# A change to a kernel

A Trainium2 kernel in Tile. Each change is traced through the code before it is run; then its result is given, and at the end why.

## The inputs

From the reference program:

~~~python
D_MODEL = 1024
BATCH = 1
SEQ = 256
DEPTH = 2
D_FF = ((8 * D_MODEL // 3 + 127) // 128) * 128
FFN_HALF = 0.5
N_SUB = 3
ML_HEADS = 4
ML_QK = D_MODEL // 2
ML_V = D_MODEL
ML_DK = ML_QK // ML_HEADS
ML_DV = ML_V // ML_HEADS
ML_CHUNK = 64
ML_IN = 2 * ML_QK + 2 * ML_V + 2 * ML_HEADS
MB_EXPAND = 2
MB_DI = MB_EXPAND * D_MODEL
MB_HEADDIM = 64
MB_HEADS = MB_DI // MB_HEADDIM
MB_GROUPS = 4
MB_HPG = MB_HEADS // MB_GROUPS
MB_STATE = 128
MB_CONV = 4
MB_CHUNK = 128
MB_CONV_DIM = MB_DI + 2 * MB_GROUPS * MB_STATE
MB_IN = 2 * MB_DI + 2 * MB_GROUPS * MB_STATE + MB_HEADS
N_MLSTM_LAYERS = (DEPTH + 1) // 2
N_MAMBA_LAYERS = DEPTH // 2
EPS = 1e-6
DEPTH_2 = 1
N_HEADS = 8
HEAD_DIM = 128
ATTN_WIDTH = N_HEADS * HEAD_DIM
CONV_WIDTH = 1024
CONV_K = 3
MOBA_BLOCK = 256
MOBA_TOPK = 3
Q_CHUNK = 8
N_BUCKETS = 32
MAX_DISTANCE = 128
IN_COLS = sum(IN_WIDTHS)
IN_OFFSETS = tuple(int(o) for o in np.cumsum(IN_WIDTHS)[:-1])
_drawn_inputs = setup_inputs
def setup_inputs(seed=0):
    out = dict(first_inputs(seed))
    for name, value in second_inputs(seed + 1).items():
        if name != "x":
            out[name + "_2"] = value
    return out
def setup_inputs(seed=0):
    import zlib
    import numpy as np
    out = dict(_drawn_inputs(seed))
    spreads = {}
    factors = {'mb_conv_b': 8.0, 'mb_D': 2.84, 'norm_g_2': 4.108, 'rel_bias_2': 14.412}
    for name, (base, spread) in spreads.items():
        noise = np.random.default_rng([zlib.crc32(name.encode()), seed]).standard_normal(out[name].shape)
        drawn = base * np.exp(spread * noise) if base else spread * noise
        out[name] = __import__('jax').numpy.asarray(drawn.astype(out[name].dtype))
    for name, factor in factors.items():
        out[name] = (out[name] * factor).astype(out[name].dtype)
    return out
~~~

## The kernel

This version passes the check below. Parts that the changes do not touch are left out, as marked.

~~~python
import math
from contextlib import ExitStack
import numpy as np
import concourse.bass as bass
import concourse.tile as tile
from concourse import mybir
from concourse._compat import with_exitstack
F32 = mybir.dt.float32
F32R = mybir.dt.float32r
AF = mybir.ActivationFunctionType
OP = mybir.AluOpType
PSUM = bass.MemoryType.PSUM
D = 1024
S = 256
KT = D // 128
D_FF = 2816
EPS = 1e-6
RAW_BUFS = 5
HL_BUFS = 6
AHEAD = 4
def bcast(row, n):
    return bass.AP(tensor=row.tensor, offset=row.offset, ap=[[0, 128], [1, n]])
class Stream:
    def __init__(self, nc, raw_pool, hl_pool):
        self.nc, self.raw_pool, self.hl_pool = nc, raw_pool, hl_pool
        self.pattern, self.turn = ("AV",), 0
        self.entries = []
        self.dma = self.cur = self.cur_unit = 0
        self.n_split = self.taken = self.freed = self.units = 0
        self.raws, self.hl, self.free_set = {}, {}, set()
    def add_w(self, src, a, b):
        n = a * b // 1024
        self.entries.append(("w", n, src, a, b))
        self.units += n
    def add_ada(self, src, a, b, info):
        self.entries.append(("ada", info, src, a, b))
    def add_call(self, fn):
        self.entries.append(("call", fn, None, 0, 0))
    def pump_dma(self):
        while self.dma < len(self.entries) and self.dma < self.cur + RAW_BUFS:
            kind, _, src, a, b = self.entries[self.dma]
            if kind != "call":
                raw = self.raw_pool.tile([128, 2048], F32, name="raw")
                self.nc.sync.dma_start(raw[:, :a * b].rearrange("p (a b) -> p a b", a=a), src)
                self.raws[self.dma] = raw
            self.dma += 1
    def step(self):
        if self.cur >= len(self.entries):
            return False
        kind, what, _, a, b = self.entries[self.cur]
        nc = self.nc
        self.pump_dma()
        if kind == "call":
            self.cur += 1
            what()
            return True
        raw = self.raws[self.cur]
        if kind == "ada":
            what[0](what, raw[:, :a * b].rearrange("p (a b) -> p a b", a=a))
            self.next_entry()
            return True
        if self.n_split - HL_BUFS >= self.freed:
            return False
        au = a // what
        hi = self.hl_pool.tile([128, 1024], F32R, name="hi")
        lo = self.hl_pool.tile([128, 1024], F32R, name="lo")
        cc = slice(1024 * self.cur_unit, 1024 * (self.cur_unit + 1))
        who = self.pattern[self.turn % len(self.pattern)]
        self.turn += 1
        if who[0] == "A":
            nc.scalar.copy(hi, raw[:, cc])
        else:
            nc.vector.tensor_copy(hi, raw[:, cc])
        (nc.vector if who[1] == "V" else nc.gpsimd).tensor_sub(lo, raw[:, cc], hi)
        self.hl[self.n_split] = tuple(t.rearrange("p (a b) -> p a b", a=au) for t in (hi, lo))
        self.n_split += 1
        self.cur_unit += 1
        if self.cur_unit == what:
            self.cur_unit = 0
            self.next_entry()
        return True
    def next_entry(self):
        self.raws.pop(self.cur)
        self.cur += 1
        self.pump_dma()
    def ahead(self, n=AHEAD):
        while self.n_split < self.taken + n:
            if not self.step():
                break
    def take(self, n=1):
        u = self.taken
        self.taken += n
        return list(range(u, u + n))
    def get(self, u):
        while self.n_split <= u:
            assert self.step(), (u, self.n_split, self.freed)
        return self.hl[u]
    def done(self, u):
        self.hl.pop(u)
        self.free_set.add(u)
        while self.freed in self.free_set:
            self.free_set.remove(self.freed)
            self.freed += 1
@with_exitstack
def tile_blocks(ctx: ExitStack, tc, x, c, ada_w, ada_b, norm_pre, norm_post, ffn_w1, ffn_w3, ffn_w2,
                ml_w_in, ml_b_gate, ml_norm_w, ml_w_out, mb_w_in, mb_conv_w, mb_conv_b, mb_dt_bias,
                mb_A_log, mb_D, mb_norm_w, mb_w_out, c_2, norm_g_2, w_ada_2, b_ada_2, w_in_2, conv_w_2,
                w_o_attn_2, w_o_conv_2, w_out_2, rel_bias_2, final_g_2, consts, out, sub0=0, n_sub=7):
    nc = tc.nc
    V, A, P, T = nc.vector, nc.scalar, nc.gpsimd, nc.tensor
    AX = mybir.AxisListType.X
    cst = ctx.enter_context(tc.tile_pool(name="cst", bufs=1))
    raw_pool = ctx.enter_context(tc.tile_pool(name="raw", bufs=RAW_BUFS))
    hl_pool = ctx.enter_context(tc.tile_pool(name="hl", bufs=HL_BUFS))
    top = ctx.enter_context(tc.tile_pool(name="top", bufs=3))
    small = ctx.enter_context(tc.tile_pool(name="small", bufs=4))
    psum = ctx.enter_context(tc.tile_pool(name="psum", bufs=4, space=PSUM))
    ctx.enter_context(tc.manual_schedule())
    mod_ctx = ExitStack()
    mod = mod_ctx.enter_context(tc.tile_pool(name="mod", bufs=1))
    acc = mod.tile([128, 3 * D], F32, name="acc")
    X = cst.tile([128, 2, D], F32, name="X")
    XH = cst.tile([128, KT, S], F32R, name="XH")
    XL = cst.tile([128, KT, S], F32R, name="XL")
    cC = cst.tile([128, 416], F32, name="cC")
    ident, tri, negm = cC[:, 0:128], cC[:, 128:256], cC[:, 256:384]
    ones = cst.tile([128, 128], F32, name="ones")
    eps = cst.tile([128, 1], F32, name="eps")
    colT = cst.tile([128, 120], F32, name="colT")
    nwT = colT[:, 104:120]
    convT = cst.tile([128, 120], F32, name="convT")
    isel = cst.tile([128, 32], F32R, name="isel")
    cs = cst.tile([128, 16], F32, name="cs")
    junk = cst.tile([128, 512], mybir.dt.bfloat16, name="junk")
    def pa(shape):
        return psum.tile(shape, F32, name="pa")
    def scr_tile():
        return top.tile([128, D], F32, name="scr")
    bg, queue = [], []
    def later(k, fn):
        queue.append([k, fn])
    def run():
        for e in list(queue):
            e[0] -= 1
            if e[0] <= 0:
                queue.remove(e)
                e[1]()
        if bg:
            try:
                next(bg[0])
            except StopIteration:
                bg.pop(0)
    def flush():
        while queue:
            queue.pop(0)[1]()
    def finish(gen=None):
        flush()
        while bg and (gen is None or gen in bg):
            run()
        flush()
    def mac(info, raw):
        _, n, k0, col, width = info
        assert owner[0] == n
        for kk in range(raw.shape[1]):
            k = k0 + kk + (8 if n == 6 else 0)
            for h in range(0, width, 1024):
                dst = acc[:, col + h:col + h + 1024]
                V.scalar_tensor_tensor(dst, raw[:, kk, h:h + 1024], cs[:, k:k + 1], dst, op0=OP.mult, op1=OP.add)
    st = Stream(nc, raw_pool, hl_pool)
    def ada_src(n):
        if n < 6:
            i, s = divmod(n, 3)
            return ada_w[i][:, s * 3 * D:(s + 1) * 3 * D], ada_b[i:i + 1, s * 3 * D:(s + 1) * 3 * D]
        return w_ada_2[0], b_ada_2[0:1, :]
    def ada_entries(n):
        w, _ = ada_src(n)
        o = [(w[k * 128:(k + 1) * 128, 0:2 * D].rearrange("(k p) n -> p k n", p=128), 1, 2 * D,
              (mac, n, k, 0, 2 * D)) for k in range(KT)]
        o += [(w[k * 128:(k + 2) * 128, 2 * D:3 * D].rearrange("(k p) n -> p k n", p=128), 2, D,
               (mac, n, k, 2 * D, D)) for k in range(0, KT, 2)]
        return o
    owner = [None]
    def acc_init(n):
        if n < n_sub:
            owner[0] = n
            P.memset(acc, 0.0)
            nc.sync.dma_start(acc[0:1, :], ada_src(n)[1])
    Gs, ABs = {}, {}
    def ada_cols(n):
        p = pa([128, 512])
        for j in range(16):
            T.matmul(p[:, j:j + 96], acc[:, j * 128:(j + 1) * 128], ones[:, 0:96], start=True, stop=True)
        g = colT[:, 16 + 8 * n:24 + 8 * n] if n < 6 else colT[:, 64:72]
        AB = ABs[n] = cst.tile([128, 16], F32, name="AB", bufs=2)
        V.scalar_tensor_tensor(AB[:, 0:8], p[:, 8:16], 1.0, g, op0=OP.add, op1=OP.mult)
        V.tensor_copy(AB[:, 8:16], p[:, 0:8])
    def ada_gate(n):
        G = Gs[n] = cst.tile([128, D], F32, name="G", bufs=2)
        if n < 6:
            nc.sync.dma_start(G, bcast(norm_post[n // 3, n % 3], D))
        for h in range(2):
            p = pa([128, 512])
            T.matmul(p, ones, acc[:, 2 * D + h * 512:2 * D + (h + 1) * 512], start=True, stop=True)
            gs = G[:, h * 512:(h + 1) * 512]
            if n < 6:
                V.scalar_tensor_tensor(gs, p, 1.0 if n % 3 == 1 else 0.5, gs, op0=OP.mult, op1=OP.mult)
            else:
                A.copy(gs, p)
    def reduce_mod(n):
        ada_cols(n)
        ada_gate(n)
        acc_init(n + 1)
    def rows(w, k0, nk, c0, n):
        return w[k0 * 128:(k0 + nk) * 128, c0:c0 + n].rearrange("(k p) n -> p k n", p=128), nk, n
    def grp(w, c0, n):
        if n == 512:
            return [rows(w, 0, 4, c0, 512), rows(w, 4, 4, c0, 512)]
        return [rows(w, 0, 8, c0, n)]
    def plan_ffn(i, j):
        w1, w3, w2 = ffn_w1[i, j], ffn_w3[i, j], ffn_w2[i, j]
        ps = []
        for g in range(6):
            n = 512 if g < 5 else 256
            ps += grp(w1, g * 512, n) + grp(w3, g * 512, n)
            if g:
                ps += [rows(w2, 4 * (g - 1) + 2 * h, 2, 0, D) for h in range(2)]
        return ps + [rows(w2, 20, 2, 0, D)]
    def plan_ml():
        w = ml_w_in[0]
        ps = grp(w, 1024, 512) + grp(w, 1536, 512) + grp(w, 2952, 128)
        for c0 in (0, 512, 2048, 2560):
            ps += grp(w, c0, 512)
        return ps + [rows(ml_w_out[0], 2 * k, 2, 0, D) for k in range(4)]
    def plan_mb():
        w, wo = mb_w_in[0], mb_w_out[0]
        z = lambda g: grp(w, 512 * g, 512)
        o = lambda g: [rows(wo, 4 * g + 2 * h, 2, 0, D) for h in range(2)]
        ps = z(0) + grp(w, 5024, 128) + grp(w, 4096, 512) + grp(w, 4608, 512)
        for g in range(4):
            ps += grp(w, 2048 + 512 * g, 512)
        return ps + z(1) + z(2) + z(3) + o(0) + o(1) + o(2) + o(3)
    def plan_hy():
        w = w_in_2[0]
        c = lambda i, j: grp(w, 1024 * i + 512 * j, 512)
        ps = c(2, 0) + c(2, 1) + c(0, 0) + c(1, 0) + c(0, 1) + c(1, 1)
        for j in range(2):
            ps += c(5, j) + c(6, j) + c(4, j) + c(7, j)
        ps += c(3, 0) + c(3, 1)
        for j in range(2):
            ps += c(8, j) + grp(w_o_attn_2[0], 512 * j, 512) + c(9, j) + grp(w_o_conv_2[0], 512 * j, 512)
        return ps + [rows(w_out_2[0], 2 * k, 2, 0, D) for k in range(4)]
    plans = [lambda: plan_ffn(0, 0), plan_ml, lambda: plan_ffn(0, 1), lambda: plan_ffn(1, 0),
             plan_mb, lambda: plan_ffn(1, 1), plan_hy]
    subs = {n: plans[n]() for n in range(sub0, n_sub)}
    e0 = ada_entries(sub0)
    for e in e0[:8]:
        st.add_ada(*e)
    extra, base = {}, 0
    for n in range(sub0, n_sub):
        ln = len(subs[n])
        if n == sub0:
            for q in range(4):
                extra.setdefault(4 + 2 * q, []).append(e0[8 + q])
            def gate_0():
                ada_gate(sub0)
                acc_init(sub0 + 1)
            extra.setdefault(13, []).append(gate_0)
        if n + 1 < n_sub:
            lo, hi = (13 if n == sub0 else 2), ln - 6
            at = np.linspace(lo, hi, 12)
            if n == 4:
                at = list(range(14, 26))
            for q, e in zip(at, ada_entries(n + 1)):
                extra.setdefault(base + int(q), []).append(e)
            extra.setdefault(base + ln - 4, []).append(lambda n=n: reduce_mod(n + 1))
        base += ln
    at = 0
    for n in range(sub0, n_sub):
        for p in subs[n]:
            st.add_w(*p)
            for e in extra.get(at, []):
                if callable(e):
                    st.add_call(e)
                else:
                    st.add_ada(*e)
            at += 1
    nc.sync.dma_start(X, x[0].rearrange("(t p) d -> p t d", p=128))
    with tc.tile_pool(name="rowc", bufs=1) as rc:
        crow = rc.tile([120, 128], F32, name="crow")
        crow2 = rc.tile([120, 128], F32, name="crow2")
        def load_rows(t, r0, src):
            n = math.prod(src.shape) // 128
            nc.scalar.dma_start(t[r0:r0 + n, :], bass.AP(tensor=src.tensor, offset=src.offset,
                                                         ap=[[128, n], [1, 128]]))
        for r0, src in ((0, c), (8, c_2), (16, norm_pre), (64, norm_g_2), (72, conv_w_2), (96, ml_norm_w), (104, mb_norm_w)):
            load_rows(crow, r0, src)
        nc.scalar.dma_start(cC, consts[:, 0:416])
        for r0, src in ((0, mb_conv_w), (96, mb_conv_b)):
            load_rows(crow2, r0, src)
        acc_init(sub0)
        V.memset(ones, 1.0)
        V.memset(eps, EPS)
        pc = pa([128, 512])
        T.transpose(pc[:, :120], crow, ident[:120, :120])
        T.transpose(pc[:, 128:248], crow2, ident[:120, :120])
        V.tensor_copy(colT, pc[:, :120])
        V.tensor_copy(convT, pc[:, 128:248])
        V.tensor_copy(isel, cC[:, 384:416])
        A.activation(cs, colT[:, 0:16], AF.Silu)
    def table(func):
        t = small.tile([128, 1], F32, name="tbl", bufs=1)
        A.activation(t, ones[:, 0:1], func)
    def rstd(ss, scale):
        A.activation(ss[:, 1:2], ss[:, 0:1], AF.Sqrt, scale=scale, bias=eps)
        V.reciprocal(ss[:, 1:2], ss[:, 1:2])
    halves = (slice(0, 512), slice(512, 1024))
    def rms(srcs, between=None):
        ss = small.tile([128, 4], F32, name="ss")
        for h in range(2):
            A.activation(junk, srcs[h], AF.Square, accum_out=ss[:, h:h + 1])
            if between is not None:
                between(h)
        V.tensor_add(ss[:, 2:3], ss[:, 0:1], ss[:, 1:2])
        rstd(ss[:, 2:4], 1.0 / D)
        return ss[:, 3:4]
    def post(tok, py, n):
        yg = scr_tile()
        def mul(h):
            hh = halves[1 - h]
            V.tensor_mul(yg[:, hh], py[1 - h], Gs[n][:, hh])
        r = rms(py, mul)
        for hh in halves:
            V.scalar_tensor_tensor(X[:, tok, hh], yg[:, hh], r, X[:, tok, hh], op0=OP.mult, op1=OP.add)
    def pre_scale(tok):
        xn = scr_tile()
        r = rms([X[:, tok, hh] for hh in halves])
        for hh in halves:
            V.tensor_scalar(xn[:, hh], X[:, tok, hh], r, None, op0=OP.mult)
        return xn
    def pre_tr(tok, xn, AB):
        hf = scr_tile()
        t0 = tok * 128
        ps = []
        for q in range(2):
            p = pa([128, 4, 128])
            ps.append(p)
            for k in range(4):
                kk = 4 * q + k
                T.transpose(p[:, k, :], xn[:, kk * 128:(kk + 1) * 128], ident)
        for k in range(4):
            for q in range(2):
                kk = 4 * q + k
                o, a, b = hf[:, kk * 128:(kk + 1) * 128], AB[:, kk:kk + 1], AB[:, 8 + kk:9 + kk]
                if q == 0:
                    A.activation(o, ps[q][:, k, :], AF.Identity, scale=a, bias=b)
                else:
                    V.tensor_scalar(o, ps[q][:, k, :], a, b, op0=OP.mult, op1=OP.add)
        for q in range(2):
            h = hf[:, halves[q]].rearrange("p (k t) -> p k t", k=4)
            kk = slice(4 * q, 4 * q + 4)
            o = XH[:, kk, t0:t0 + 128]
            if q == 0:
                V.tensor_copy(o, h)
            else:
                A.copy(o, h)
            V.tensor_sub(XL[:, kk, t0:t0 + 128], h, o)
    class Tail:
        def __init__(self, n):
            self.n, self.xn = n, {}
        def begin(self):
            table(AF.Sqrt)
            st.pattern = ("AP",)
        def y(self, tok, py):
            post(tok, py, self.n)
            if self.n + 1 < n_sub:
                self.xn[tok] = pre_scale(tok)
                if tok:
                    table(AF.Silu)
        def first(self):
            if self.n + 1 < n_sub:
                pre_tr(0, self.xn[0], ABs[self.n + 1])
        def second(self):
            pre_tr(1, self.xn[1], ABs[self.n + 1])
            st.pattern = ("AV",)
    def proj_t(n, xh, xl, evac):
        ps, nct, kk = {}, n // 128, 0
        while kk < KT:
            u, = st.take()
            hi, lo = st.get(u)
            nk = hi.shape[1]
            for ct in range(nct):
                if kk == 0:
                    ps[ct] = pa([128, S])
                cc = slice(ct * 128, (ct + 1) * 128)
                for k in range(nk):
                    x1, x2 = xh[:, kk + k], xl[:, kk + k]
                    last = kk + k == KT - 1
                    T.matmul(ps[ct], hi[:, k, cc], x1, start=(kk + k == 0), stop=False)
                    T.matmul(ps[ct], hi[:, k, cc], x2, start=False, stop=False)
                    T.matmul(ps[ct], lo[:, k, cc], x1, start=False, stop=last)
                if kk + nk == KT:
                    evac(ct, ps[ct])
                if ct + 1 == nct:
                    st.done(u)
                if nct == 1 or ct == nct // 2 - 1 or ct + 1 == nct:
                    st.ahead()
                    run()
            kk += nk
    def unit_b(hi, lo, xh, xl, k0, ps, tok):
        nk = hi.shape[1]
        tt = slice(tok * 128, (tok + 1) * 128)
        for k in range(nk):
            kk = k0 + k
            T.matmul(ps, xh[:, kk, tt], hi[:, k], start=(kk == 0), stop=False)
            T.matmul(ps, xh[:, kk, tt], lo[:, k], start=False, stop=False)
            T.matmul(ps, xl[:, kk, tt], hi[:, k], start=False, stop=(kk == KT - 1))
    def group_b(xh, xl, evac, between=None):
        us = st.take(4)
        if between is not None:
            for tok in range(2):
                ps = pa([128, 512])
                for i, u in enumerate(us):
                    hi, lo = st.get(u)
                    unit_b(hi, lo, xh, xl, 2 * i, ps, tok)
                    if tok:
                        st.done(u)
                    if tok or i > 1:
                        st.ahead()
                evac(tok, ps)
                if tok == 0:
                    between()
            return
        ps = [pa([128, 512]) for _ in range(2)]
        for i, u in enumerate(us):
            hi, lo = st.get(u)
            for tok in range(2):
                unit_b(hi, lo, xh, xl, 2 * i, ps[tok], tok)
                if i == 3:
                    evac(tok, ps[tok])
                if tok:
                    st.done(u)
                st.ahead()
                run()
    def unit_wide(u, gh, gl, k, py, tok, first, last):
        hi, lo = st.get(u)
        tt = slice(tok * 128, (tok + 1) * 128)
        for a, b, f, l in ((gh, hi, first, False), (gh, lo, False, False), (gl, hi, False, last)):
            for h in range(2):
                hh = slice(h * 512, (h + 1) * 512)
                T.matmul(py[tok][h], a[:, k, tt], b[:, 0, hh], start=f, stop=l)
    def wide(n, gh, gl, py, first):
        for k, u in enumerate(st.take(n)):
            for tok in range(2):
                unit_wide(u, gh, gl, k, py, tok, first and k == 0, False)
                if tok:
                    st.done(u)
                st.ahead()
                run()
    def wide_end(parts, py, tail):
        finish()
        us = [(u, gh, gl, k) for gh, gl, ks in parts for k, u in zip(ks, st.take(len(ks)))]
        tail.begin()
        for tok in range(2):
            for i, (u, gh, gl, k) in enumerate(us):
                if tok and i == 3:
                    tail.first()
                unit_wide(u, gh, gl, k, py, tok, False, i == len(us) - 1)
                if tok:
                    st.done(u)
                    st.ahead()
            tail.y(tok, py[tok])
    def y_pool(es):
        pool = es.enter_context(tc.tile_pool(name="psy", bufs=4, space=PSUM))
        return lambda: pool.tile([128, 512], F32, name="py")
    def transpose_split(src, gh, gl, p):
        for k in range(4):
            T.transpose(p[:, k], src[:, 128 * k:128 * k + 128], ident)
        A.copy(gh, p)
        V.tensor_sub(gl, p, gh)
    def split_later(g, gh, gl, k=1):
        later(k, lambda: A.copy(gh, g))
        later(k + 1, lambda: P.tensor_sub(gl, g, gh))
    def ffn(tail, between):
        with ExitStack() as es:
            work = es.enter_context(tc.tile_pool(name="ffn", bufs=2))
            py_tile = y_pool(es)
            py, prev = {}, None
            for g in range(6):
                n = 512 if g < 5 else 256
                sil = work.tile([128, 4, S], F32, name="sil")
                gf = work.tile([128, 4, S], F32, name="gf")
                gh = work.tile([128, 4, S], F32R, name="gh")
                gl = work.tile([128, 4, S], F32R, name="gl")
                if g == 0:
                    flat = lambda t: t.rearrange("p (t c) s -> p t (c s)", t=2)
                    sb, gb = flat(sil), flat(gf)
                    group_b(XH, XL, lambda tok, p: A.activation(sb[:, tok], p, AF.Silu), between)
                    group_b(XH, XL, lambda tok, p: V.tensor_mul(gb[:, tok], p, sb[:, tok]))
                    def transposes(gb, gh, gl):
                        yield
                        for tok in range(2):
                            p = py_tile().rearrange("p (k t) -> p k t", k=4)
                            tt = slice(128 * tok, 128 * tok + 128)
                            transpose_split(gb[:, tok], gh[:, :, tt], gl[:, :, tt], p)
                            yield
                    bg.append(transposes(gb, gh, gl))
                else:
                    def e1(ct, p):
                        A.activation(sil[:, ct], p, AF.Silu)
                    def e3(ct, p):
                        V.tensor_mul(gf[:, ct], p, sil[:, ct])
                        split_later(gf[:, ct], gh[:, ct], gl[:, ct])
                    proj_t(n, XH, XL, e1)
                    proj_t(n, XH, XL, e3)
                    if g == 1:
                        finish()
                        py = {t: [py_tile(), py_tile()] for t in range(2)}
                    if g < 5:
                        wide(4, *prev, py, g == 1)
                    else:
                        wide(2, *prev, py, False)
                        wide_end([(*prev, (2, 3)), (gh, gl, (0, 1))], py, tail)
                prev = (gh, gl)
    def log1p_exp(dst, e, shape):
        z = small.tile(shape, F32, name="lz", bufs=1)
        z2 = small.tile(shape, F32, name="lz2", bufs=1)
        V.tensor_scalar(z, e, 2.0, None, op0=OP.add)
        V.reciprocal(z, z)
        V.tensor_mul(z, z, e)
        V.tensor_mul(z2, z, z)
        V.tensor_scalar(dst, z2, 1.0 / 17.0, None, op0=OP.mult)
        for k in range(15, 1, -2):
            V.scalar_tensor_tensor(dst, dst, 1.0 / k, z2, op0=OP.add, op1=OP.mult)
        V.scalar_tensor_tensor(dst, dst, 1.0, z, op0=OP.add, op1=OP.mult)
        V.tensor_scalar(dst, dst, 2.0, None, op0=OP.mult)
    def mlstm(tail, between):
        with ExitStack() as es:
            wk = es.enter_context(tc.tile_pool(name="ml", bufs=1))
            py_tile = y_pool(es)
            NUM = wk.tile([128, 2, 4, 260], F32, name="NUM")
            SO = wk.tile([128, 2, D], F32, name="SO")
            bgt = wk.tile([128, 8], F32, name="bgt")
            FL = wk.tile([128, 2, 4], F32, name="FL")
            gh = wk.tile([128, KT, S], F32R, name="gh")
            gl = wk.tile([128, KT, S], F32R, name="gl")
            ready = set()
            nc.sync.dma_start(bgt, bcast(ml_b_gate[0], 8))
            with tc.tile_pool(name="mlc", bufs=1) as wc:
                V1 = wc.tile([128, 2, 4, 260], F32, name="V1")
                Q = wc.tile([128, 4, S], F32, name="Q")
                K = wc.tile([128, 4, S], F32, name="K")
                gT = wc.tile([128, S], F32, name="gT")
                P.memset(V1[:, :, :, 256:257], 1.0)
                for g in range(2):
                    group_b(XH, XL, lambda tok, p: A.copy(V1[:, tok, 2 * g:2 * g + 2, 0:256],
                                                          p.rearrange("p (h d) -> p h d", h=2)),
                            between if g == 0 else None)
                proj_t(128, XH, XL, lambda ct, p: A.copy(gT, p))
                def core():
                    t4 = lambda name: wc.tile([128, 2, 4], F32, name=name)
                    gt = wc.tile([128, 2, 8], F32, name="gt")
                    lf, tn, B, u, M = (t4(n) for n in ("lf", "tn", "B", "u", "M"))
                    r = wc.tile([128, 4], F32, name="r")
# ... lines 564 to 584 left out
                    def bc_rows(v):
                        ps = [py_tile().rearrange("p (h t) -> p h t", h=4) for _ in range(2)]
                        for t in range(2):
                            for h in range(4):
                                T.matmul(ps[t][:, h], v[:, t, h:h + 1].to_broadcast([128, 128]), ident,
                                         start=True, stop=True)
                        return ps
# ... lines 592 to 623 left out
                    yield
                    while "qk" not in ready:
                        yield
                    ps = {}
# ... lines 628 to 648 left out
                def norm(hp, tiles):
                    hs = slice(2 * hp, 2 * hp + 2)
                    den = wk.tile([128, 4, 4], F32, name="den", bufs=2)
# ... lines 652 to 666 left out
                    V.tensor_mul(den[:, 3], den[:, 0], den[:, 2])
                    while ("o", hp) not in ready:
                        yield
                    for t in range(2):
# ... lines 671 to 691 left out
                    yield
                bg.append(core())
                proj_t(512, XH, XL, lambda ct, p: A.copy(Q[:, ct], p))
                proj_t(512, XH, XL, lambda ct, p: A.activation(K[:, ct], p, AF.Copy, scale=float(128 ** -0.5)))
                ready.add("qk")
                for g in range(2):
                    group_b(XH, XL, lambda tok, p: A.activation(SO[:, tok, halves[g]], p, AF.Sigmoid))
                    ready.add(("o", g))
                    if g == 0:
                        bg.append(norm(0, py_tile))
                finish()
            bg.append(norm(1, lambda: pa([128, 512])))
            py = {t: [py_tile(), py_tile()] for t in range(2)}
            wide(4, gh, gl, py, True)
            wide_end([(gh, gl, (4, 5, 6, 7))], py, tail)
    def mamba(tail, between):
        with ExitStack() as es:
            pm = es.enter_context(tc.tile_pool(name="mb", bufs=1))
            XS = pm.tile([128, 2, 2048], F32, name="XS")
            GM = pm.tile([128, 4, 2, 128], F32, name="GM")
            C1 = pm.tile([128, 4, 128], F32, name="C1")
            Bt = pm.tile([128, 4, 128], F32, name="Bt")
            R = pm.tile([128, S], F32R, name="R")
            bc = pm.tile([128, 3, 32], F32, name="bc")
            dt = pm.tile([128, 2, 32], F32, name="dt")
            a = pm.tile([128, 2, 32], F32, name="a")
            ws = pm.tile([128, 32], F32, name="ws")
            ea = pm.tile([128, 32], F32, name="ea")
# ... lines 720 to 723 left out
            def z_group(g, between=None):
                zs[g] = pm.tile([128, 2, 512], F32, name="zs", bufs=3)
                group_b(XH, XL, lambda tok, p: A.copy(zs[g][:, tok], p), between)
                ready.add(("z", g))
            z_group(0, between)
            ce = ExitStack()
            cpool = ce.enter_context(tc.tile_pool(name="psc", bufs=4, space=PSUM))
            def cp():
                return cpool.tile([128, 512], F32, name="cp")
            with tc.tile_pool(name="mbp", bufs=4) as pp, tc.tile_pool(name="mbq", bufs=1) as pq:
                BT = pq.tile([128, 4, S], F32, name="BT")
                CT = pq.tile([128, 4, S], F32, name="CT")
                dT = pq.tile([128, S], F32, name="dT")
                xc = {}
                def conv(ch, ct, p, dst):
                    pad = pp.tile([128, 259], F32, name="pad")
                    y = pp.tile([128, S], F32, name="cy")
# ... lines 741 to 745 left out
                    def taps():
                        for k in (2, 1, 0):
                            V.scalar_tensor_tensor(y, pad[:, k:k + 256], w(k), y, op0=OP.mult, op1=OP.add)
                    def last():
                        A.activation(dst, y, AF.Silu)
                        ready.add(("conv", ch))
                    later(2 + ct // 2, taps)
                    later(4 + ct // 2, last)
                def wait_conv(c0):
                    while any(("conv", c0 + i) not in ready for i in range(4)):
                        yield
                def dt_math():
                    tn = pq.tile([128, 2, 32], F32, name="tn")
                    da = pq.tile([128, 2, 64], F32, name="da")
                    sp = pq.tile([128, 2, 32], F32, name="sp")
                    rh = pq.tile([128, S], F32R, name="rh")
# ... lines 762 to 817 left out
                def x_tr(g):
                    yield from wait_conv(4 * g)
                    yield
                    for t in range(2):
                        p = cp().rearrange("p (c d) -> p c d", c=4)
                        for ct in range(4):
                            T.transpose(p[:, ct], xc[g][:, ct, chunk(t)], ident)
                        yield
                        A.copy(XS[:, t, 512 * g:512 * (g + 1)], p.rearrange("p c d -> p (c d)"))
                    ready.add(("x", g))
                proj_t(128, XH, XL, lambda ct, p: A.copy(dT, p))
                st.pattern = ("AV", "AP", "VV", "AP")
                bg.append(dt_math())
                proj_t(512, XH, XL, lambda ct, p: conv(16 + ct, ct, p, BT[:, ct]))
                proj_t(512, XH, XL, lambda ct, p: conv(20 + ct, ct, p, CT[:, ct]))
                bg.append(bc_math())
                for g in range(4):
                    xc[g] = scr_tile().rearrange("p (c t) -> p c t", c=4)
                    proj_t(512, XH, XL, lambda ct, p: conv(4 * g + ct, ct, p, xc[g][:, ct]))
                    bg.append(x_tr(g))
                st.pattern = ("AV",)
                z_group(1)
                finish()
            pc = es.enter_context(tc.tile_pool(name="mbc", bufs=1))
            xdt = pc.tile([128, 2, 512], F32, name="xdt")
# ... lines 843 to 845 left out
            def core(g, bank):
                hs = slice(8 * g, 8 * g + 8)
                yo = XS[:, :, 512 * g:512 * (g + 1)]
                W = scr_tile()
# ... lines 850 to 855 left out
                for s in range(9):
                    i = s - 1
                    if 0 <= i < 4:
                        if i % 2 == 0:
                            E2 = scr_tile()
                        E = Es[i] = E2[:, 512 * (i % 2):512 * (i % 2) + 512].rearrange("p (j t) -> p j t", j=2)
# ... lines 862 to 903 left out
                    yield
                gates.append(gating(g, bank))
            def gating(g, bank):
                yo = XS[:, :, 512 * g:512 * (g + 1)]
                while ("z", g) not in ready:
                    yield
                A.activation(zs[g], zs[g], AF.Silu)
# ... lines 911 to 913 left out
                ss = small.tile([128, 2, 2], F32, name="ssm")
# ... lines 915 to 922 left out
                gh = pc.tile([128, 4, S], F32R, name="gh", bufs=2)
                gl = pc.tile([128, 4, S], F32R, name="gl", bufs=2)
# ... lines 925 to 937 left out
            def both(gens):
                gens = list(gens)
                while gens or gates:
                    if gens:
                        try:
                            next(gens[0])
                        except StopIteration:
                            gens.pop(0)
                    if gates:
                        try:
                            next(gates[0])
                        except StopIteration:
                            gates.pop(0)
                    yield
            def until(test):
                while not test():
                    run()
            pab = lambda: pa([128, 512])
            bg.append(both([core(0, cp), core(1, cp)]))
            z_group(2)
            until(lambda: 0 in gcur)
# ... lines 959 to 962 left out
            py = {t: [py_tile(), py_tile()] for t in range(2)}
            bg.append(both([core(2, pab), core(3, pab)]))
            wide(4, *gcur[0], py, True)
            wide(4, *gcur[1], py, False)
            until(lambda: 2 in gcur)
            wide(4, *gcur[2], py, False)
            finish()
            wide_end([(*gcur[3], (0, 1, 2, 3))], py, tail)
    def hybrid(between):
        with ExitStack() as es:
            py_tile = y_pool(es)
            ph = es.enter_context(tc.tile_pool(name="hy", bufs=1))
            at = ph.tile([128, 8, S], F32, name="at")
            CH = ph.tile([128, 8, S], F32R, name="CH")
            CL = ph.tile([128, 8, S], F32R, name="CL")
            with tc.tile_pool(name="hya", bufs=1) as pq:
                TB = pq.tile([128, 8, S], F32, name="TB")
                VV = pq.tile([128, 2, D], F32, name="VV")
                Q = at
                K = pq.tile([128, 8, S], F32, name="K")
                nc.sync.dma_start(TB, bass.AP(tensor=rel_scr.tensor, offset=rel_scr.offset + 127,
                                              ap=[[8 * 384 - 1, 128], [384, 8], [1, S]]))
                for g in range(2):
                    group_b(XH, XL, lambda tok, p: A.copy(VV[:, tok, halves[g]], p), between if g == 0 else None)
                parts = (slice(0, 256), slice(256, 384))
                def head(h):
# ... lines 989 to 992 left out
                    L = pq.tile([128, 384], F32, name="L", bufs=3)
                    m = small.tile([128, 6], F32, name="mx")
# ... lines 995 to 1012 left out
                    PT = pq.tile([128, 384], F32, name="PT", bufs=2)
# ... lines 1014 to 1019 left out
                    yield
                    A.copy(at[:, h], p[:, 0:256])
                def attention():
                    live = []
                    for s in range(4 * 8 + 8):
                        if s % 4 == 0 and s < 32:
                            live.append(head(s // 4))
                        for g in list(live):
                            try:
                                next(g)
                            except StopIteration:
                                live.remove(g)
                        yield
                for j in range(2):
                    proj_t(512, XH, XL, lambda ct, p: A.activation(Q[:, 4 * j + ct], p, AF.Copy,
                                                                  scale=float(128 ** -0.5)))
                    proj_t(512, XH, XL, lambda ct, p: A.copy(K[:, 4 * j + ct], p))
                bg.append(attention())
                with tc.tile_pool(name="hyc", bufs=1) as pc:
                    u = pc.tile([128, 4, 258], F32, name="u")
                    y = pc.tile([128, 4, S], F32, name="y")
                    P.memset(u[:, :, 0:2], 0.0)
                    w = lambda k, ch: colT[:, 72 + 8 * k + ch:73 + 8 * k + ch]
                    for j in range(2):
                        def e_cc(ct, p):
                            A.copy(u[:, ct, 2:258], p)
                        def e_cx(ct, p):
                            ch = 4 * j + ct
                            V.tensor_mul(u[:, ct, 2:258], p, u[:, ct, 2:258])
                            def taps():
                                for k in (1, 0):
                                    V.scalar_tensor_tensor(y[:, ct], u[:, ct, k:k + 256], w(k, ch), y[:, ct],
                                                           op0=OP.mult, op1=OP.add)
                            later(1, lambda: A.activation(y[:, ct], u[:, ct, 2:258], AF.Copy, scale=w(2, ch)))
                            later(2, taps)
                        def e_cb(ct, p):
                            V.tensor_mul(y[:, ct], p, y[:, ct])
                        def e_gc(ct, p):
                            tmp = pc.tile([128, S], F32, name="tmp", bufs=4)
                            A.activation(tmp, p, AF.Silu)
                            later(1, lambda: P.tensor_mul(tmp, tmp, y[:, ct]))
                            split_later(tmp, CH[:, 4 * j + ct], CL[:, 4 * j + ct], 3)
# ... lines 1062 to 1064 left out
            po = es.enter_context(tc.tile_pool(name="hyo", bufs=1))
            AH = po.tile([128, 8, S], F32R, name="AH")
            AL = po.tile([128, 8, S], F32R, name="AL")
            MH = po.tile([128, 8, S], F32R, name="MH")
            ML = po.tile([128, 8, S], F32R, name="ML")
            fg = po.tile([128, D], F32, name="fg")
            nc.sync.dma_start(fg, bcast(final_g_2, D))
            for j in range(2):
                def e_ga(ct, p):
                    tmp = po.tile([128, S], F32, name="tmp", bufs=4)
                    k = 4 * j + ct
                    A.activation(tmp, p, AF.Silu)
                    later(1, lambda: P.tensor_mul(tmp, tmp, at[:, k]))
                    split_later(tmp, AH[:, k], AL[:, k], 3)
                proj_t(512, XH, XL, e_ga)
            for j in range(2):
                ym = po.tile([128, 4, S], F32, name="ym")
# ... lines 1082 to 1087 left out
                def e_yc(ct, p):
                    k = 4 * j + ct
                    V.tensor_mul(sc[:, ct], p, sc[:, ct])
                    later(1, lambda: P.tensor_add(ym[:, ct], ym[:, ct], sc[:, ct]))
                    split_later(ym[:, ct], MH[:, k], ML[:, k], 2)
                proj_t(512, CH, CL, e_yc)
            flush()
            class Last(Tail):
                def begin(self):
                    table(AF.Sqrt)
                def first(self):
                    pass
                def y(self, tok, py):
                    yg = scr_tile()
                    for h, hh in enumerate(halves):
                        V.tensor_mul(yg[:, hh], py[h], Gs[6][:, hh])
                        V.tensor_add(X[:, tok, hh], X[:, tok, hh], yg[:, hh])
                    r = rms([X[:, tok, hh] for hh in halves])
                    for hh in halves:
                        V.scalar_tensor_tensor(X[:, tok, hh], X[:, tok, hh], r, fg[:, hh], op0=OP.mult, op1=OP.mult)
                        nc.sync.dma_start(out[0, 128 * tok:128 * (tok + 1), hh], X[:, tok, hh])
# ... lines 1109 to 1111 left out
    rel_scr = nc.dram_tensor("rel_scr", [128, 8 * 384], F32).ap()
    def bias_table():
        with tc.tile_pool(name="rel", bufs=1) as wr:
            rel = wr.tile([128, 8], F32, name="rel")
            oh = wr.tile([128, 384], F32, name="oh")
            st8 = wr.tile([128, 8, 384], F32, name="st8")
# ... lines 1118 to 1125 left out
            nc.scalar.dma_start(rel_scr, st8.rearrange("p h j -> p (h j)"))
    st.pump_dma()
    prev = Tail(sub0 - 1)
    for t in range(2):
        prev.xn[t] = pre_scale(t)
    if n_sub > 6:
        bias_table()
    while st.cur < 8:
        st.step()
    ada_cols(sub0)
    prev.first()
    for n in range(sub0, n_sub):
        tail = Tail(n)
        if n == 1:
            mlstm(tail, prev.second)
        elif n == 4:
            mamba(tail, prev.second)
        elif n == 6:
            mod_ctx.close()
            hybrid(prev.second)
        else:
            ffn(tail, prev.second)
        prev = tail
    if n_sub < 7:
        mod_ctx.close()
# ... lines 1151 to 1164 left out
_INS = ['x', 'c', 'ada_w', 'ada_b', 'norm_pre', 'norm_post', 'ffn_w1', 'ffn_w3', 'ffn_w2', 'ml_w_in',
# ... lines 1166 to 1168 left out
_OUTS = [((1, 256, 1024), 'float32')]
def kernel(**inputs):
# ... lines 1171 to 1177 left out
    for name, a in [(n, inputs[n]) for n in _INS] + [("consts", constants())]:
        a = _np.ascontiguousarray(a)
        arrays[f"in_{name}_dram"] = a
        args.append(nc.dram_tensor(f"in_{name}_dram", a.shape, _mybir.dt.from_np(a.dtype), kind="ExternalInput").ap())
    for i, (shape, dtype) in enumerate(_OUTS):
        dt = _mybir.dt.from_np(_np.dtype(dtype))
        args.append(nc.dram_tensor(f"out_{i}_dram", shape, dt, kind="ExternalOutput").ap())
# ... lines 1185 to 1189 left out
~~~

## The check

Each version is built for the chip and then run in the instruction-level simulator with its race detector on. The run must end, and the outputs must be finite and agree with the reference within bounds. A version can fail by a data race, a semaphore race, a deadlock, NaN or inf, wrong values, a read of memory that it has not written, or a refusal by the build. The simulator fills memory that was never written with NaN and refuses most reads of bytes that still belong to an earlier tile. Tile gives a tile its slot at its first write; tiles of one tag take their slots in the order in which the code first writes them, while other ready work may be reordered; a deadlock over slots is found when the kernel is built.

## Change 1, to the kernel above

~~~diff
--- before.py
+++ after.py
@@ -266,13 +266,16 @@
                 acc_init(sub0 + 1)
             extra.setdefault(13, []).append(gate_0)
         if n + 1 < n_sub:
-            lo, hi = (13 if n == sub0 else 2), ln - 6
+            lo, hi, end = (13, 22, 24) if n == sub0 else (4, ln - 6, ln - 4)
             at = np.linspace(lo, hi, 12)
+            if n == 1 and sub0 == 0:
+                at = [-8, -7, -6, -5, -4, -3, 4, 5, 6, 8, 9, 10]
+                end = 12
             if n == 4:
-                at = list(range(14, 26))
+                at = range(14, 26)
             for q, e in zip(at, ada_entries(n + 1)):
                 extra.setdefault(base + int(q), []).append(e)
-            extra.setdefault(base + ln - 4, []).append(lambda n=n: reduce_mod(n + 1))
+            extra.setdefault(base + end, []).append(lambda n=n: reduce_mod(n + 1))
         base += ln
     at = 0
     for n in range(sub0, n_sub):
~~~

### Trace

1. The hunk, line by line.
 - `lo, hi, end = (13, 22, 24) if n == sub0 else (4, ln - 6, ln - 4)` moves the twelve ada entries and the reduce call of the first sub-block, and starts later sub-blocks at 4 instead of 2.
 - `if n == 1 and sub0 == 0` sets offsets -8..-3, 4, 5, 6, 8, 9, 10 and `end = 12`.
 - `range(14, 26)` replaces the list, with the same values.
 - `extra.setdefault(base + end, [])` places `reduce_mod`.
 - Touched: order on `acc`, tag `raw` (5 slots), tags `AB` and `G` (2 slots), and tag `pa` (4 PSUM slots). No shapes change.

2. Plan lengths. An ffn has 4 + 4·6 + 4 + 1 = 33 pieces, ml 2+2+1+8+4 = 17, mb 29. Bases are therefore 0, 33, 50, 83, 116, 145.

3. Does `assert owner[0] == n` still hold?
 - `gate_0` at 13 is appended before the ada(1) entries at 13, and sets the owner to 1. `linspace(13, 22, 12)` gives 13, 13, 14, ..., 22.
 - `reduce_mod(1)` follows piece 24 and `acc_init(2)` sets the owner to 2. The first ada(2) entry is at 33-8 = 25, and the last at 43.
 - `reduce_mod(2)` is at 45, and ada(3) begins at 54.
 - For n = 4 the last entry and the reduce share index 25, with the entry appended first. The assertion holds.

4. Do the two `AB` and `G` slots suffice? `G` of 2 is created after piece 45. During tail 0 only 66 units are taken, so at most 70 are split, which is piece 34. The last read of `G` of 0 therefore precedes it. `AB` of 0 is read by `prev.second` in group 0, before piece 24 is reached. These close.

5. Where does each reduce call land, since `ada_cols` does `p = pa([128, 512])` and the pool has `bufs=4`? `proj_t` with n = 512 has `nct` = 4 and creates `ps[0..3]` at `kk == 0`, holding all four slots until `evac` at `kk + nk == KT`. So it matters which unit the call falls in.

6. Units in ffn 0. A [4, 512] piece gives 2048/1024 = 2 units of two k each (`au = 4 // 2`), so `proj_t` over 512 takes four units, kk = 0, 2, 4, 6. Program use is: group 0 units 0–7, g1 8–15, wide 16–19, g2 20–27, wide 28–31, g3 32–39, wide 40–43, g4 w1 44–47 and w3 48–51, wide 52–55, g5 w1 56–57. Piece 24 is units 48 and 49; the call is the stream entry after it.

7. The old placements, as a check of the method.
 - `gate_0` after piece 13 runs once 28 units are split and another is wanted: unit 24, target 29, at ct = 1 with kk = 0. Only `ps[0]` and `ps[1]` are live, so two slots are free.
 - The old reduce after piece 29 (60 units) runs in unit 56, where n = 256 and `nct` = 2, at ct = 0 with one live.
 Both fit.

8. The new reduce after piece 24, by hand.
 - Wide units 40–43 take four at once: taken 44, target 48. After `done(43)`, n_split = 48.
 - Unit 44: taken 45, target 49, unit 48 is split at ct = 1. By ct = 3, `ps[0..3]` all exist.
 - Unit 45: target 50, unit 49 is split, n_split = 50, and the loop stops.
 - Unit 46, kk = 4, ct = 1: target 51, so `ahead` calls `step`, which finds `kind == "call"` and runs `reduce_mod(1)`.
 - `self.n_split - HL_BUFS >= self.freed` does not cut this short: 50-6 = 44 < 46, and the call branch returns before that test anyway.

9. State at that call: four `pa` tiles, each with matmuls of kk = 4..7 still to come and `evac` only in unit 47. `ada_cols` asks for a fifth. Its first write, `T.matmul(p[:, j:j + 96], ...)`, is placed on TensorE ahead of the remaining matmuls into `ps`. The slot waits for a `ps` tile's release, which depends on its later matmuls and evacuation. The Trainium skill states that MATMULs start and complete in program order, and `manual_schedule` keeps the written order, so those matmuls cannot pass the waiting one. This is a cycle.

10. Can `py` slots or another tag help? `pa` draws only from `psum`, and `py_tile` is a separate pool. Nothing closes the cycle.

11. The remaining place, `reduce_mod(2)` after ml piece 12: 25 units of ml are split by then. The SO group for g = 1 takes units 21–24, so the call falls in `group_b` with two `pa` live. That fits. Parts of `core` and `norm` are left out, but the printed `norm(0, py_tile)` uses the other pool.

12. Weighing: ownership, `G`, `AB` and the ml call are sound. The first sub-block's reduce at 24 asks for a fifth `pa` slot in the middle of a four-tile accumulation, on every schedule. The forecast is a slot deadlock, expected to be found when the kernel is built.

Verdict before the run: it deadlocks (chance of passing: 5 in 100).

### Result

The version deadlocked.

~~~text
DeadlockException: Deadlock detected!
Tile pa_1606 (needed by I-1607, InstMatmult from kernel.py::192) is waiting for a slot of tag 'pa' (without tag= or offset=, a tile's tag is its name) of pool 'psum' (bufs=4); all of that tag's slots are held by pa_1532, pa_1539, pa_1550, pa_1557.
If the tiles on a line above must be live at the same time, raise bufs= for their tag or give some of them another tag.
  line 1188, in kernel: with _tile.TileContext(nc) as tc:
~~~

## Trying a fix

Steps 8 and 9 found this: pa_1606, wanted by I-1607, is the fifth tile of `ada_cols`; pa_1532, pa_1539, pa_1550 and pa_1557 are `ps[0..3]`. `reduce_mod(1)` must run with a slot free. Piece 22 suits: its 46 units fill during `wide` unit 40, which holds no `pa`.

~~~diff
--- before.py
+++ after.py
@@ -267,5 +267,5 @@
             extra.setdefault(13, []).append(gate_0)
         if n + 1 < n_sub:
-            lo, hi, end = (13, 22, 24) if n == sub0 else (4, ln - 6, ln - 4)
+            lo, hi, end = (13, 22, 22) if n == sub0 else (4, ln - 6, ln - 4)
             at = np.linspace(lo, hi, 12)
             if n == 1 and sub0 == 0:
~~~

Before `wide` 44 units are split; it raises the target to 48, so units 44 and 45, the last ada entry and then the call run with all four `pa` slots drained. At index 22 the entry is appended before the call, and ownership passes to 2 well before index 25. `G` and `AB` still use two slots each. The ml call finds two `pa` live. What remains is a risk in the left-out lines or in the moved ada entries. Chance of passing: 90 in 100.

The patched version passed the check.

The pass confirms that the call fits at 22. The patch cures the fault for the check; the version was not run on a chip. It gives up the two-piece gap after the last ada entry. `gate_0` still relies on counted `pa` slots but needs no mending. Two corrections: "the fifth tile of `ada_cols`" is its one tile, the fifth of `pa`; "two `pa` live" is one written: `ps[1]` has no slot yet.

## Why change 1 failed

A tag cannot give more live tiles than its `bufs`, and where `manual_schedule` keeps the written order, a tile that TensorE writes in the middle of an accumulation cannot wait for a slot that only the rest of that accumulation frees. The rule comes from the message and from the order of the TensorE writes. Earlier, the kernel was protected by `ln - 4` = 29, which the stream reached in unit 56 with one `pa` live.

On a chip. The build stops while the instructions are being ordered, so no program exists and nothing reaches a chip.

The trace in hindsight. The forecast was right, by the real cause. Steps 6, 8 and 9 decided it.

Step 9 says too much in "each with matmuls of kk = 4..7 still to come": `ps[0]` and `ps[1]` had already had kk = 4 and 5, so only 6 and 7 remained for them; `ps[2]` and `ps[3]` had all four left. The cycle is unaffected.

Step 9's "`manual_schedule` keeps the written order" was an assumption about the builder; the result agrees with it.

Step 11 counts two `pa` live. Both are created, but the call comes after the first `unit_b` of unit 21, when only `ps[0]` has been written and holds a slot. Its conclusion that the call fits stands, and the patched version, which leaves that call where the change put it, passed.

To carry over. When a callback fired from a prefetch stream is moved, count units to find where in the consumer it runs, and add the most tiles of a tag that it holds at once to those that already hold slots there. Here a four-column projection leaves no spare `pa` slot once its four tiles are open.
